# Tail of the feed-forward stage: last down-projection block, final RMS norm, and output transpose and store

A Trainium2 kernel in Tile, reviewed for correctness before it was run.

## The reference

~~~python
import jax, jax.numpy as jnp
from jax import lax
import numpy as np
D_MODEL = 2048
BATCH = 1
SEQ = 256
DEPTH = 1
GDN_HEADS = 8
GDN_DK = D_MODEL // 16
GDN_DV = D_MODEL // GDN_HEADS
GDN_QK = GDN_HEADS * GDN_DK
GDN_V = GDN_HEADS * GDN_DV
CONV_WIDTH = 4
RET_HEADS = 8
RET_DK = D_MODEL // 16
RET_DV = D_MODEL // RET_HEADS
RET_QK = RET_HEADS * RET_DK
RET_V = RET_HEADS * RET_DV
ROPE_BASE = 10000.0
CHUNK = 64
D_FF = ((8 * D_MODEL // 3 + 255) // 256) * 256
EPS = 1e-6
IN_SPLITS = (2 * GDN_QK + GDN_V, GDN_V, GDN_HEADS, GDN_HEADS,
             RET_QK, RET_QK, RET_V, RET_V, D_MODEL, D_MODEL)
N_IN = sum(IN_SPLITS)
kernel_name = "hybrid_gdn_retention_gated_merge"
def rmsnorm(x, w):
    xf = x.astype(jnp.float32)
    xf = xf * lax.rsqrt(jnp.mean(xf * xf, axis=-1, keepdims=True) + EPS)
    return xf.astype(x.dtype) * w
def group_norm_heads(o, w):
    mu = jnp.mean(o, axis=-1, keepdims=True)
    var = jnp.mean(jnp.square(o - mu), axis=-1, keepdims=True)
    return (o - mu) * lax.rsqrt(var + EPS) * w.reshape(o.shape[2], o.shape[3]).astype(jnp.float32)
def l2norm(x):
    return x * lax.rsqrt(jnp.sum(x * x, axis=-1, keepdims=True) + EPS)
def split_cols(p):
    offs = [int(o) for o in np.cumsum(IN_SPLITS)[:-1]]
    return jnp.split(p, offs, axis=-1)
def causal_conv(x, w):
    width, s = w.shape[0], x.shape[1]
    xp = jnp.pad(x, ((0, 0), (width - 1, 0), (0, 0)))
    out = xp[:, 0:s] * w[0]
    for j in range(1, width):
        out = out + xp[:, j:j + s] * w[j]
    return out
def rotary(x):
    d, s = x.shape[-1], x.shape[1]
    inv = ROPE_BASE ** (-jnp.arange(0, d, 2, dtype=jnp.float32) / d)
    ang = jnp.arange(s, dtype=jnp.float32)[:, None] * inv[None, :]
    cos = jnp.cos(ang)[None, :, None, :]
    sin = jnp.sin(ang)[None, :, None, :]
    x1, x2 = x[..., : d // 2], x[..., d // 2:]
    return jnp.concatenate([x1 * cos - x2 * sin, x2 * cos + x1 * sin], axis=-1)
def to_chunks(t):
    b, s, h, d = t.shape
    return t.reshape(b, s // CHUNK, CHUNK, h, d).transpose(0, 3, 1, 2, 4)
def to_chunks_scalar(t):
    b, s, h = t.shape
    return t.reshape(b, s // CHUNK, CHUNK, h).transpose(0, 3, 1, 2)
def from_scan(o):
    n, b, h, c, d = o.shape
    return o.transpose(1, 0, 3, 2, 4).reshape(b, n * c, h, d)
def gated_delta_rule(q, k, v, beta, g):
    c = q.shape[-2]
    incl = jnp.tril(jnp.ones((c, c), dtype=bool))
    strict = jnp.tril(jnp.ones((c, c), dtype=bool), -1)
    g = jnp.cumsum(g, axis=-1)
    decay = jnp.exp(jnp.where(incl, g[..., :, None] - g[..., None, :], -jnp.inf))
    kb = k * beta[..., None]
    a = jnp.where(strict, jnp.einsum('bhnid,bhnjd->bhnij', kb, k) * decay, 0.0)
    t = a + jnp.eye(c, dtype=a.dtype)
    u = lax.linalg.triangular_solve(t, v * beta[..., None], left_side=True, lower=True, unit_diagonal=True)
    w = lax.linalg.triangular_solve(t, kb * jnp.exp(g)[..., None], left_side=True, lower=True, unit_diagonal=True)
    attn = jnp.einsum('bhnid,bhnjd->bhnij', q, k) * decay
    def step(state, xs):
        q_c, k_c, u_c, w_c, g_c, attn_c = xs
        v_new = u_c - jnp.einsum('bhcd,bhde->bhce', w_c, state)
        o_c = (jnp.einsum('bhcd,bhde->bhce', q_c * jnp.exp(g_c)[..., None], state)
               + jnp.einsum('bhij,bhje->bhie', attn_c, v_new))
        g_last = g_c[..., -1:]
        state = (state * jnp.exp(g_last)[..., None]
                 + jnp.einsum('bhcd,bhce->bhde', k_c * jnp.exp(g_last - g_c)[..., None], v_new))
        return state, o_c
    b, h, _, _, dk = q.shape
    dv = v.shape[-1]
    s0 = jnp.zeros((b, h, dk, dv), jnp.float32)
    xs = tuple(jnp.moveaxis(z, 2, 0) for z in (q, k, u, w, g, attn))
    _, o = lax.scan(step, s0, xs)
    return from_scan(o)
def retention_chunked(q, k, v, log_gamma):
    c = q.shape[-2]
    pos = jnp.arange(c, dtype=jnp.float32)
    dist = pos[:, None] - pos[None, :]
    dmat = jnp.exp(jnp.where(dist >= 0, dist * log_gamma[:, None, None], -jnp.inf))
    scores = jnp.einsum('bhnid,bhnjd->bhnij', q, k) * dmat[:, None]
    intra = jnp.einsum('bhnij,bhnje->bhnie', scores, v)
    xi = jnp.exp((pos + 1.0) * log_gamma[:, None])[:, :, None]
    zeta = jnp.exp((c - 1.0 - pos) * log_gamma[:, None])[:, :, None]
    gamma_c = jnp.exp(c * log_gamma)[:, None, None]
    def step(state, xs):
        q_c, k_c, v_c = xs
        o_c = jnp.einsum('bhcd,bhde->bhce', q_c, state) * xi
        state = state * gamma_c + jnp.einsum('bhcd,bhce->bhde', k_c * zeta, v_c)
        return state, o_c
    b, h, _, _, dk = q.shape
    dv = v.shape[-1]
    s0 = jnp.zeros((b, h, dk, dv), jnp.float32)
    xs = tuple(jnp.moveaxis(z, 2, 0) for z in (q, k, v))
    _, inter = lax.scan(step, s0, xs)
    return from_scan(jnp.moveaxis(intra, 2, 0) + inter)
def setup_inputs(seed: int = 0) -> dict:
    key = jax.random.key(seed)
    ks = jax.random.split(key, 16)
    f32 = jnp.float32
    x = jax.random.normal(ks[0], (BATCH, SEQ, D_MODEL), f32)
    norm1_w = 1.0 + 0.02 * jax.random.normal(ks[1], (DEPTH, D_MODEL), f32)
    w_in = jax.random.normal(ks[2], (DEPTH, D_MODEL, N_IN), f32) * D_MODEL ** -0.5
    conv_w = jax.random.normal(ks[3], (DEPTH, CONV_WIDTH, 2 * GDN_QK + GDN_V), f32) * CONV_WIDTH ** -0.5
    a_log = jnp.log(jax.random.uniform(ks[4], (DEPTH, GDN_HEADS), f32, 1.0, 16.0))
    dt = jnp.exp(jax.random.uniform(ks[5], (DEPTH, GDN_HEADS), f32, float(np.log(1e-3)), float(np.log(1e-1))))
    dt_bias = dt + jnp.log(-jnp.expm1(-dt))
    gdn_norm_w = 1.0 + 0.02 * jax.random.normal(ks[6], (DEPTH, GDN_DV), f32)
    ret_norm_w = 1.0 + 0.02 * jax.random.normal(ks[7], (DEPTH, RET_V), f32)
    w_out = jax.random.normal(ks[8], (DEPTH, D_MODEL, D_MODEL), f32) * D_MODEL ** -0.5
    norm2_w = 1.0 + 0.02 * jax.random.normal(ks[9], (DEPTH, D_MODEL), f32)
    w_gate = jax.random.normal(ks[10], (DEPTH, D_MODEL, D_FF), f32) * D_MODEL ** -0.5
    w_up = jax.random.normal(ks[11], (DEPTH, D_MODEL, D_FF), f32) * D_MODEL ** -0.5
    w_down = jax.random.normal(ks[12], (DEPTH, D_FF, D_MODEL), f32) * D_FF ** -0.5
    norm_f_w = 1.0 + 0.02 * jax.random.normal(ks[13], (D_MODEL,), f32)
    return {"x": x, "norm1_w": norm1_w, "w_in": w_in, "conv_w": conv_w, "a_log": a_log,
            "dt_bias": dt_bias, "gdn_norm_w": gdn_norm_w, "ret_norm_w": ret_norm_w,
            "w_out": w_out, "norm2_w": norm2_w, "w_gate": w_gate, "w_up": w_up,
            "w_down": w_down, "norm_f_w": norm_f_w}
def reference(x, norm1_w, w_in, conv_w, a_log, dt_bias, gdn_norm_w, ret_norm_w,
              w_out, norm2_w, w_gate, w_up, w_down, norm_f_w):
    b, s, _ = x.shape
    f32 = jnp.float32
    log_gamma = jnp.log1p(-jnp.exp2(-5.0 - jnp.arange(RET_HEADS, dtype=f32)))
    h = x
    for l in range(DEPTH):
        u = rmsnorm(h, norm1_w[l])
        proj = u @ w_in[l]
        a_qkv, a_z, a_b, a_a, r_q, r_k, r_v, r_g, gate_a, gate_b = split_cols(proj)
        qkv = jax.nn.silu(causal_conv(a_qkv, conv_w[l])).astype(f32)
        q_a = l2norm(qkv[..., :GDN_QK].reshape(b, s, GDN_HEADS, GDN_DK)) * GDN_DK ** -0.5
        k_a = l2norm(qkv[..., GDN_QK:2 * GDN_QK].reshape(b, s, GDN_HEADS, GDN_DK))
        v_a = qkv[..., 2 * GDN_QK:].reshape(b, s, GDN_HEADS, GDN_DV)
        beta = jax.nn.sigmoid(a_b.astype(f32))
        g = -jnp.exp(a_log[l].astype(f32)) * jax.nn.softplus(a_a.astype(f32) + dt_bias[l].astype(f32))
        o_a = gated_delta_rule(to_chunks(q_a), to_chunks(k_a), to_chunks(v_a),
                               to_chunks_scalar(beta), to_chunks_scalar(g))
        o_a = rmsnorm(o_a, gdn_norm_w[l].astype(f32)) * jax.nn.silu(a_z.astype(f32).reshape(b, s, GDN_HEADS, GDN_DV))
        o_a = o_a.reshape(b, s, GDN_V).astype(x.dtype)
        q_b = rotary(r_q.astype(f32).reshape(b, s, RET_HEADS, RET_DK))
        k_b = rotary(r_k.astype(f32).reshape(b, s, RET_HEADS, RET_DK)) * RET_DK ** -0.5
        v_b = r_v.astype(f32).reshape(b, s, RET_HEADS, RET_DV)
        o_b = retention_chunked(to_chunks(q_b), to_chunks(k_b), to_chunks(v_b), log_gamma)
        o_b = group_norm_heads(o_b, ret_norm_w[l]).reshape(b, s, RET_V) * jax.nn.silu(r_g.astype(f32))
        o_b = o_b.astype(x.dtype)
        mixed = jax.nn.sigmoid(gate_a) * o_a + jax.nn.sigmoid(gate_b) * o_b
        h = h + mixed @ w_out[l]
        hn = rmsnorm(h, norm2_w[l])
        h = h + (jax.nn.silu(hn @ w_gate[l]) * (hn @ w_up[l])) @ w_down[l]
    return rmsnorm(h, norm_f_w)
_drawn_inputs = setup_inputs
def setup_inputs(seed=0):
    import zlib
    import numpy as np
    out = dict(_drawn_inputs(seed))
    spreads = {}
    factors = {'norm1_w': 3.097,
     'gdn_norm_w': 26.863,
     'ret_norm_w': 26.787,
     'norm2_w': 12.971,
     'norm_f_w': 7.703}
    for name, (base, spread) in spreads.items():
        noise = np.random.default_rng([zlib.crc32(name.encode()), seed]).standard_normal(out[name].shape)
        drawn = base * np.exp(spread * noise) if base else spread * noise
        out[name] = __import__('jax').numpy.asarray(drawn.astype(out[name].dtype))
    for name, factor in factors.items():
        out[name] = (out[name] * factor).astype(out[name].dtype)
    return out
~~~

## The kernel before

This version passed the check below.

Parts that the change does not touch are left out, as marked.

~~~python
from contextlib import ExitStack
import concourse.bass as bass
import concourse.tile as tile
from concourse import mybir
from concourse._compat import with_exitstack
F32 = mybir.dt.float32
F32R = mybir.dt.float32r
AF = mybir.ActivationFunctionType
ALU = mybir.AluOpType
P = 128
D = 2048
KT = D // P
S = 256
NC = S // P
EPS = 1e-6
DK = 128
NBLK = 4
PAIR = 0
NWARM = 10
HOLD, SUMS_AT = 2, 14
EARLY = 28
Q2 = 2
W_AT0, W_AT, W_TR0, W_TR = 6, 1, 5, 1
PAUSE_M, PAUSE_P = 2, 2
SP_BEFORE, SP_AFTER = 2, 1
SBLK = [(), (2, 3), (2, 3), (3,)]
SPOS = [(), ((7, 7), (16, 8)), ((6, 9), (15, 9)), ((10, 14),)]
SIDE = [(b, i) for b in range(NBLK) for i in SBLK[b]]
MAIN = [(b, i) for b in range(NBLK) for i in range(5) if i not in SBLK[b]]
MAN0 = 30
DLY, STEP = 1, 2
PARTS = [(0, 3), (3, 6), (6, 9), (9, 11)]
PLAIN = [0, 2, 5, 8, 10]
NGRP = 11
STD = [4 * g + i for g in PLAIN for i in range(4)]
SGRP = [4 * g for g in range(NGRP) if g not in PLAIN]
ROW = [([("group", 0), ("group", 2)], [1]), ([("down", 0), ("group", 5)], [3, 4]), ([("down", 1), ("group", 8)], [6, 7]),
       ([("down", 2, (0, 1, 2)), ("group", 10), ("down", 2, (3,))], [9]), ([("down", 3)], [])]
WBUFS = dict(raw=3, hi=2, lo=2)
T1B, T2B = 6, 2
AHEAD, AHEAD2, FETCH = 1, 2, 1
C_ID, C_U, C_L = 0, 128, 256
C_IC = 384
C_MK = C_IC + 32
C_COS = C_MK + 5 * 32
C_SIN = C_COS + S
C_END = C_SIN + S
# ... lines 48 to 52 left out
):
    nc = tc.nc
    V, A_, PE, G = nc.vector, nc.scalar, nc.tensor, nc.gpsimd
    PSUM = bass.MemoryType.PSUM
    con = ctx.enter_context(tc.tile_pool(name="con", bufs=1))
    wts = ctx.enter_context(tc.tile_pool(name="wts", bufs=2))
    act = ctx.enter_context(tc.tile_pool(name="act", bufs=1))
    pp = ctx.enter_context(tc.tile_pool(name="pp", bufs=2, space=PSUM))
    mx = ctx.enter_context(tc.tile_pool(name="mx", bufs=2, space=PSUM))
    sp = ctx.enter_context(tc.tile_pool(name="sp", bufs=4, space=PSUM))
    turns_of = {"unit": 0, "mix": 0}
    sp_free = []
    def ps_sums(name):
        return sp.tile([P, 512], F32, tag="sp", name=name)
    def ps_turn(who, pools, name):
        turns_of[who] += 1
        tag, pool = pools[turns_of[who] % len(pools)]
        return pool.tile([P, 512], F32, tag=tag, name=name)
    def sums_away():
        return unit[0] >= len(sp_free) or sp_free[unit[0]]
    def ps_mix(name):
        if first[0] and unit[0] < EARLY:
            return ps_turn("mix", [("mx", mx), ("pp", pp)], name)
# ... lines 76 to 97 left out
    def wtile(tag, name, dt=F32R):
        bufs = WBUFS[tag]
        if tag in more:
            pool, n = more[tag]
            n[0] += 1
            if n[0] % (bufs + 1) == 0:
                return pool.tile([P, 2048], dt, tag=tag, name=f"{tag}_{name}")
        return wts.tile([P, 2048], dt, tag=tag, name=f"{tag}_{name}", bufs=bufs)
# ... lines 106 to 140 left out
    def fetch_pair(src, raw):
# ... lines 142 to 145 left out
        V.tensor_tensor(out=rv[:, 7], in0=rv[:, 3], in1=rv[:, 6], op=ALU.subtract)
    def after(n, fn):
        events.setdefault(done[0] + n, []).append(fn)
    def chain(gen):
# ... lines 150 to 155 left out
        step()
    def run_units(upto=None):
        while unit[0] < (len(units) if upto is None else upto):
            i = unit[0]
# ... lines 160 to 171 left out
    def flush():
        while events:
            done[0] += 1
            for fn in events.pop(done[0], []):
                fn()
    def feature_major(src, nk, a, name, evac, joined=False):
        o = []
        def begin():
            o.append(ps_unit(f"ps_{name}")[:, :2 * S if joined else S])
        def products(hi, lo, k0, k1):
            for k in range(k0, k1):
                w = hi[:, k * P:(k + 1) * P]
                if joined:
                    PE.matmul(o[0], w, flat(a(k)), start=(k == 0), stop=(k == nk - 1), skip_group_check=True)
                    continue
                PE.matmul(o[0], w, a(k)[:, 0], start=(k == 0), stop=False)
                PE.matmul(o[0], w, a(k)[:, 1], start=False, stop=False)
            for k in range(k0, k1):
                PE.matmul(o[0][:, :S], lo[:, k * P:(k + 1) * P], a(k)[:, 0], start=False, stop=(k == nk - 1),
                          skip_group_check=joined)
        def compute(hi, lo):
            begin()
            g = nk if unit[0] != 3 or not first[0] else nk // Q2
            for k in range(0, nk, g):
                products(hi, lo, k, k + g)
            evac(o[0])
        compute.steps = begin, products, lambda: evac(o[0])
        units.append((src, nk * P, name, compute))
    def start_pair(before):
        c = [units[i][3].steps for i in range(2)]
        for i in range(2):
            fetched.append(wtile("raw", units[i][2], F32))
            parts.append((wtile("hi", units[i][2]), wtile("lo", units[i][2])))
            loaded.append(parts[i])
        for q in range(4):
            before(q)
            r = slice(512 * q, 512 * q + 512)
            for i in range(2):
                nc.sync.dma_start(fetched[i][:, r], units[i][0][:, r])
                split_part(i, r)
        def both(*_):
# ... lines 213 to 219 left out
        w = parts[:2]
        units[0] = units[0][:3] + (lambda hi, lo: None,)
        units[1] = units[1][:3] + (both,)
    def flat(t):
        return t.rearrange("p a b -> p (a b)")
    def token_major(src, uh, ul, name, evac, bank):
        pst = []
        def part(kg):
            def compute(hi, lo):
                if kg == 0:
                    pst.extend(bank(f"ps_{name}_{c}") for c in range(NC))
                for c in range(NC):
                    for j in range(4):
                        k = kg * 4 + j
                        w = hi[:, j * 512:(j + 1) * 512]
                        PE.matmul(pst[c], uh[:, k, c * P:(c + 1) * P], w, start=(k == 0), stop=False)
                        PE.matmul(pst[c], ul[:, k, c * P:(c + 1) * P], w, start=False, stop=False)
                for c in range(NC):
                    for j in range(4):
                        k = kg * 4 + j
                        PE.matmul(pst[c], uh[:, k, c * P:(c + 1) * P], lo[:, j * 512:(j + 1) * 512],
                                  start=False, stop=(k == KT - 1))
                if kg == 3:
                    evac(pst)
            return compute
        for kg in range(4):
            units.append((src[kg], 2048, f"{name}_{kg}", part(kg)))
    def token_major_tiles(src, operand, groups, name, evac, bank, by_chunk=False):
        pst = []
        def part(i, g):
            def compute(hi, lo):
                uh, ul = operand(g)
                last = i == len(groups) - 1
                if i == 0:
                    pst.extend(bank(f"ps_{name}_{c}") for c in range(NC))
                def products(c, w, x, start, stop):
                    w = w.rearrange("p (f k n) -> p k f n", f=4, k=4)
                    for k in range(4):
                        for q, u in enumerate(x):
                            PE.matmul(pst[c], u[:, k, c * P:(c + 1) * P], w[:, k],
                                      start=(start and k == 0 and q == 0), stop=(stop and k == 3))
                for c in range(NC):
                    products(c, hi, (uh, ul), i == 0, False)
                    if by_chunk and last:
                        products(c, lo, (uh,), False, True)
                        evac(c, pst[c])
                if by_chunk and last:
                    return
                for c in range(NC):
                    products(c, lo, (uh,), False, last)
                if last:
                    for c in range(NC):
                        evac(c, pst[c])
            return compute
        for i, g in enumerate(groups):
            units.append((src(g).rearrange("f p n -> p f n"), 2048, f"{name}_{i}", part(i, g)))
    def strassen(src, x, zt, name, then, before=None):
        ah, al, sh, sl = x
        T = []
        def lhs(h):
            def a(j, k, c):
                return (ah if h else al)[:, 2 * j + k, c * P:(c + 1) * P]
            def m(j, i):
                return (sh if h else sl)[:, j, i]
            return (
                (lambda j: a(j, 0, 0), 0, 2, 0),
                (lambda j: a(j, 1, 0), 2, 0, 0),
                (lambda j: a(j, 1, 1), 6, 1, 0),
                (lambda j: m(j, 0), 3, 3, 0),
                (lambda j: m(j, 1), 5, 0, 1),
                (lambda j: m(j, 2), 4, 2, 1),
                (lambda j: m(j, 3), 1, 1, 1),
            )
        def part(j):
            def compute(hi, lo):
                if j == 0:
                    T.extend(ps_sums(f"pst_{name}_{i}") for i in range(4))
                for w, h in ((hi, True), (hi, False), (lo, True)):
                    for op, slot, bank, half in lhs(h):
                        PE.matmul(T[bank][:, half * S:(half + 1) * S], op(j), w[:, slot * 256:(slot + 1) * 256],
                                  start=(j == 0 and w is hi and h and half == 0),
                                  stop=(j == KT // 2 - 1 and w is lo), skip_group_check=True)
                if j == KT // 2 - 1:
                    if before:
# ... lines 304 to 308 left out
        def finish():
            Z, s1 = zt(name)
            A_.activation(s1, T[2][:, 0:S], AF.Copy)
            V.tensor_tensor(out=Z[:, 0:2], in0=two(T[0]), in1=s1.unsqueeze(1).to_broadcast([P, 2, S]), op=ALU.add)
            V.tensor_tensor(out=Z[:, 2], in0=T[2][:, S:], in1=Z[:, 1], op=ALU.add)
            V.tensor_tensor(out=Z[:, 3:5], in0=T[3][:, 0:S].unsqueeze(1).to_broadcast([P, 2, S]), in1=Z[:, 1:3],
                            op=ALU.add)
            V.tensor_tensor(out=Z[:, 2:4], in0=two(T[1]), in1=Z[:, 2:4], op=ALU.add)
            then((Z[:, 0:4:3], Z[:, 2:5:2]))
        return [(src[j], PAIR, f"{name}_{j}", part(j)) for j in range(KT // 2)]
    def token_sums(hw, sm, shq, slq):
        A = hw.rearrange("p (a b) t -> p a b t", a=2)
        a11, a21, a12, a22 = A[:, :, 0, 0:P], A[:, :, 0, P:S], A[:, :, 1, 0:P], A[:, :, 1, P:S]
        V.tensor_tensor(out=sm[:, :, 0], in0=a21, in1=a22, op=ALU.add)
        V.tensor_tensor(out=sm[:, :, 2], in0=a21, in1=a11, op=ALU.subtract)
        V.tensor_tensor(out=sm[:, :, 1], in0=sm[:, :, 0], in1=a11, op=ALU.subtract)
        V.tensor_tensor(out=sm[:, :, 3], in0=a12, in1=sm[:, :, 1], op=ALU.subtract)
        def fl4(t):
            return t.rearrange("p a b t -> p (a b t)")
        A_.activation(fl4(shq), fl4(sm), AF.Copy)
        V.tensor_tensor(out=fl4(slq), in0=fl4(sm), in1=fl4(shq).bitcast(F32), op=ALU.subtract)
    def spread(main, other, lead=1, tail=0):
        out, k = [], 0
        span = max(len(main) - lead - tail, 1)
        for i, u in enumerate(main):
            out.append(u)
            upto = min(len(other), max(0, (i + 1 - lead) * len(other) // span)) if i + 1 > lead else 0
            while k < upto:
                out.append(other[k])
                k += 1
        return out + other[k:]
    w1s = con.tile([P, KT], F32, name="w1s")
    cs = con.tile([P, C_END], F32, name="cs")
    ident = cs[:, C_ID:C_ID + P]
    uincl = cs[:, C_U:C_U + P]
    lstr = cs[:, C_L:C_L + P]
    ones = con.tile([P, P], F32, name="ones")
    V.memset(ones, 1.0)
    wz = wts.tile([P, 2048], F32R, tag="lo", name="wz", bufs=WBUFS["lo"])
    V.memset(wz[:, 0:512].bitcast(F32), 0.0)
    A_.activation(wz[:, 512:1024], wz[:, 0:512].bitcast(F32), AF.Copy)
    pz = ps_mix("pz")
    for i in range(NWARM):
        PE.matmul(pz, wz[:, 512:640], wz[:, 512:1024], start=True, stop=True)
    mhalf = con.tile([P, 16], F32, name="mhalf")
# ... lines 354 to 356 left out
    def rms_scale(ss, r, name):
        t = con.tile([P, NC], F32, tag="rms_t", name=f"rms_{name}")
# ... lines 359 to 361 left out
        dg = con.tile([P, NC, P], F32, tag="rms_d", name=f"dg_{name}")
# ... lines 363 to 366 left out
    u2 = act.tile([P, KT, 2, S], F32R, tag="a0", name="u2")
    uh, ul = u2[:, :, 0], u2[:, :, 1]
    xs = act.tile([P, KT, S], F32, tag="a2", name="xs")
    xq = act.tile([P, KT, S], F32, tag="a3", name="xq")
    mm = {}
    mix = tc.tile_pool(name="mix", bufs=1)
    mixp = mix.__enter__()
    def t1(name, n=S):
        return mixp.tile([P, 260], F32, tag="t1", name=name, bufs=T1B)[:, :n]
    def t2(name):
        return mixp.tile([P, 512], F32, tag="t2", name=name, bufs=T2B)
    def mt(shape, tag, name, dt=F32):
        return mixp.tile(shape, dt, tag=tag, name=name)
    rstd_t = mixp.tile([P, NC], F32, name="rstd_t")
    rstd_b = mixp.tile([P, S], F32, name="rstd_b")
    Ei = mixp.tile([P, NBLK, 4, P], F32, name="Ei")
    usl = mixp.tile([P, KT // 2, 4, P], F32R, name="usl")
    beta = mixp.tile([P, NC, 8], F32, name="beta")
    eg = mixp.tile([P, NC, 8], F32, name="eg")
    neg = mixp.tile([P, NC, 8], F32, name="neg")
    el = mixp.tile([P, NC, 8], F32, name="el")
    cvw = mixp.tile([P, 32, 4], F32, name="cvw")
    gws = mixp.tile([P, S], F32, name="gws")
    def halves(t):
        return t.rearrange("p (a b) -> p a b", a=2)
    def z_tiles(name):
        return mt([P, 5, S], "Z", f"Z_{name}"), t1(f"s1_{name}")
    def v4(ps, n=P):
        return ps[:, :4 * n].rearrange("p (a b) -> p a b", a=4)
    def cb4(off, n):
        return cs[:, off:off + n].unsqueeze(1).to_broadcast([P, 4, n])
    def conv_unit(b, i, name, dst, then):
        def evac(o):
            if done[0] <= HOLD + 1:
                after(HOLD + 1 - done[0], lambda: finish(o))
# ... lines 402 to 422 left out
    def new_parts(i):
        mm[i] = act.tile([P, KT // 2, 2, S], F32R, tag=f"a{2 + i}", name=f"m{i}")
# ... lines 425 to 435 left out
    def sums_of_u():
        mm["ush"] = act.tile([P, KT // 2, 4, P], F32R, tag="a3", name="ush")
# ... lines 438 to 450 left out
    def block(b):
        hs = slice(2 * b, 2 * b + 2)
        T = {}
# ... lines 454 to 473 left out
        def head_dst(kind, h):
# ... lines 475 to 478 left out
            return dst
        def head_then(nxt=None, wait=1):
            def then(d):
                if nxt:
                    after(wait, nxt)
            return then
        def triangle():
# ... lines 486 to 533 left out
            MT = T["MT"] = mt([P, 4, P], "MT", f"MT_{b}")
# ... lines 535 to 537 left out
            Q = mt([P, 4, 32], "Pc", f"Q_{b}")
# ... lines 539 to 550 left out
            R = mt([P, 4, 32], "R", f"R_{b}")
            RT = mt([P, 4, 32], "RT", f"RT_{b}")
# ... lines 553 to 665 left out
        def rot_evac(i):
            def evac(ps):
                o = t1(f"ro_{b}_{i}")
                A_.activation(o, ps[:, S:], AF.Copy)
# ... lines 670 to 683 left out
        def scores():
            rot = T["rot"]
            sc = T["sc"]
            for h in range(2):
# ... lines 688 to 690 left out
                V.tensor_tensor(out=sc[:, h], in0=ps[:, 0:3 * P], in1=sc[:, h], op=ALU.mult)
        def rv_evac(pst):
            vr = T["vr"] = mt([P, NC, 512], "rv", f"vr_{b}")
            for c in range(NC):
# ... lines 695 to 727 left out
        def gate_evac(i, which, silu):
            def evac(pst):
                if which + "_done" not in T:
                    after(1, lambda: evac(pst))
# ... lines 732 to 736 left out
                else:
                    run(pst)
            def run(pst):
                o = T[which]
                for c in range(NC):
# ... lines 742 to 759 left out
        def merge(j):
# ... lines 761 to 769 left out
            if b // 2 not in mm:
                if j == 0:
                    mm["wait"] = flat(mt([P, 5, S], "Z", "wait"))
                A_.activation(mm["wait"][:, 512 * j:512 * j + 512], ps, AF.Copy)
                return
            hv, lv = merged_parts(b, j)
# ... lines 776 to 855 left out
    def decay():
# ... lines 857 to 869 left out
        for c in range(NC):
            V.tensor_scalar(out=ab[:, c], in0=pab[:, c * 16:(c + 1) * 16], scalar1=rstd_t[:, c:c + 1],
                            scalar2=None, op0=ALU.mult)
        av = mt([P, NC, 8], "av", "av")
        V.tensor_tensor(out=av, in0=ab[:, :, 8:16], in1=dt8.unsqueeze(1).to_broadcast([P, NC, 8]), op=ALU.add)
        A_.activation(beta, ab[:, :, 0:8], AF.Sigmoid)
        ea = mt([P, 8], "ea", "ea")
# ... lines 877 to 879 left out
        tex = mt([P, NC, 8], "tex", "tex")
        A_.activation(tex, tabs, AF.Exp, scale=-1.0)
        tln = mt([P, NC, 8], "tln", "tln")
        A_.activation(tln, tex, AF.Ln, bias=1.0)
        sp = mt([P, NC, 8], "sp", "sp")
        gt = mt([P, NC, 8], "gt", "gt")
        V.scalar_tensor_tensor(out=sp, in0=av, scalar=0.0, in1=tln, op0=ALU.max, op1=ALU.add)
        V.scalar_tensor_tensor(out=gt, in0=sp, scalar=-1.0, in1=ea.unsqueeze(1).to_broadcast([P, NC, 8]),
                               op0=ALU.mult, op1=ALU.mult)
        gflat = gt.rearrange("p c h -> p (c h)")
        yield
        pe_ = ps_mix("pe")
        PE.matmul(pe_[:, 0:16], uincl, gflat, start=True, stop=True)
        PE.matmul(pe_[:, 16:32], lstr, gflat, start=True, stop=True)
        A_.activation(eg.rearrange("p c h -> p (c h)"), pe_[:, 0:16], AF.Exp)
        A_.activation(el.rearrange("p c h -> p (c h)"), pe_[:, 16:32], AF.Exp)
        V.tensor_scalar(out=neg, in0=eg, scalar1=-1.0, scalar2=None, op0=ALU.mult)
        for b in range(NBLK):
            pd = ps_mix(f"pd_{b}")
            lg = v4(t2(f"lg_{b}"))
            for p in range(4):
                c, h = p // 2, 2 * b + p % 2
                V.tensor_scalar(out=lg[:, p], in0=lstr, scalar1=gt[:, c, h:h + 1], scalar2=None, op0=ALU.mult)
                PE.matmul(pd[:, p * P:(p + 1) * P], lg[:, p], uincl, start=True, stop=True)
            A_.activation(flat(Ei[:, b]), pd, AF.Exp)
            V.tensor_tensor(out=Ei[:, b], in0=Ei[:, b], in1=uincl.unsqueeze(1).to_broadcast([P, 4, P]), op=ALU.mult)
    events.setdefault(SUMS_AT, []).append(lambda: chain(sums_of_u()))
    events.setdefault(HOLD + 1, []).insert(0, squares)
    events.setdefault(HOLD + 1, []).insert(1, lambda: (input_norm(), after(1, lambda: chain(decay()))))
    run_units()
    flush()
    mix.__exit__(None, None, None)
    units.clear()
    loaded.clear()
    fetched.clear()
    parts.clear()
    events.clear()
    done[0] = unit[0] = 0
    first[0] = False
    with tc.tile_pool(name="ffn", bufs=1) as ffn:
        for tag in WBUFS:
            more[tag] = ffn, [0]
        hT = ffn.tile([P, 24, S], F32, tag="f", name="hT")
        for q in range(2):
            nc.scalar.dma_start(hT[:, 8 * q:8 * q + 8], xT[:, 8 * q:8 * q + 8])
        w2s = ffn.tile([P, KT], F32, name="w2s")
        nc.scalar.dma_start(w2s, w2)
        wfs = ffn.tile([P, KT], F32, name="wfs")
        nc.scalar.dma_start(wfs, wf)
        h2 = act.tile([P, KT, 2, S], F32R, tag="a0", name="h2")
        hh, hl = h2[:, :, 0], h2[:, :, 1]
        sh = act.tile([P, KT // 2, 4, P], F32R, tag="a2", name="sh")
        sl = act.tile([P, KT // 2, 4, P], F32R, tag="a3", name="sl")
        y = ffn.tile([P, NC, D], F32, name="y")
        rt2 = ffn.tile([P, NC], F32, name="rt2")
        sq = [ffn.tile([P, NC, 4], F32, name=f"sq{i}") for i in range(2)]
        def two(t):
            return t.rearrange("p (a b) -> p a b", a=2)
        def square(i, c, q, src):
            junk = ffn.tile([P, 512], F32, tag="jk", name=f"jk{i}_{c}_{q}")
            A_.activation(junk, src, AF.Square, accum_out=sq[i][:, c, q:q + 1])
        def rstd(i, r, cs_):
            n = f"{i}_{cs_.start}"
            w = cs_.stop - cs_.start
            t = ffn.tile([P, NC], F32, tag="rq", name=f"rq{n}", bufs=2)[:, :w]
            V.tensor_reduce(out=t, in_=sq[i][:, cs_], axis=mybir.AxisListType.X, op=ALU.add)
            V.tensor_scalar(out=t, in0=t, scalar1=1.0 / D, scalar2=EPS, op0=ALU.mult, op1=ALU.add)
            G.tensor_tensor(out=r[:, cs_], in0=t, in1=mhalf[:, :w], op=ALU.pow)
        def wo_evac(f):
            def evac(o):
                for i in range(2):
                    V.tensor_tensor(out=hT[:, f], in0=o[:, i * S:(i + 1) * S], in1=hT[:, f], op=ALU.add)
                A_.activation(hh[:, f], hT[:, f], AF.Copy, scale=w2s[:, f:f + 1])
                V.scalar_tensor_tensor(out=hl[:, f], in0=hT[:, f], scalar=w2s[:, f:f + 1], in1=hh[:, f].bitcast(F32),
                                       op0=ALU.mult, op1=ALU.subtract)
                if f % 4 == 3:
                    after(1, lambda: turn_h(f // 4))
                    after(2 if f == KT - 1 else 1, lambda: sums_of_h(f // 4))
            return evac
        def turn_h(q):
            for c in range(NC):
                ps = ps_mix(f"py_{q}_{c}")
                for j in range(4):
                    PE.transpose(out=ps[:, j * P:(j + 1) * P], in_=hT[:, 4 * q + j, c * P:(c + 1) * P], identity=ident)
                A_.activation(y[:, c, 512 * q:512 * q + 512], ps, AF.Copy)
                square(0, c, q, ps)
            if q == 3:
                after(1, lambda: rstd(0, rt2, slice(0, NC)))
        def sums_of_h(q):
            hw = ffn.tile([P, 5, S], F32, tag="Z", name=f"hw{q}")[:, 0:4]
            for j in range(4):
                A_.activation(hw[:, j], hT[:, 4 * q + j], AF.Copy, scale=w2s[:, 4 * q + j:4 * q + j + 1])
            sm = ffn.tile([P, 2, 4, P], F32, tag="sg", name=f"sm{q}", bufs=2)
            r = slice(2 * q, 2 * q + 2)
            token_sums(hw, sm, sh[:, r], sl[:, r])
        def z_tiles(name):
            return ffn.tile([P, 5, S], F32, tag="Z", name=f"Z_{name}"), \
                ffn.tile([P, S], F32, tag="s1", name=f"s1_{name}")
        fhl = {}
        downs, turns, turned = [0], [], []
        part_of = {g: pi for pi, (g0, g1) in enumerate(PARTS) for g in range(g0, g1)}
        last = len(PARTS) - 1
        def get_f(pi):
            if pi not in fhl:
                if pi == last:
                    t = act.tile([P, 16, S], F32R, tag="a3", name=f"f{pi}")
                else:
                    t = ffn.tile([P, 24, S], F32R, tag="f", name=f"f{pi}")
                n = 4 * (PARTS[pi][1] - PARTS[pi][0])
                fhl[pi] = t[:, :n], t[:, n:2 * n]
            return fhl[pi]
        def may_turn(g):
            pi = part_of[g]
            return sides_left[0] == 0 if pi == last else downs[0] >= pi
        def run_turns():
            for g, fn in list(turns):
                if may_turn(g):
                    turns.remove((g, fn))
                    after(1, fn)
        def group(g):
            H = {}
            def gate(c, z):
                if c == 0:
                    H["sg"] = ffn.tile([P, 4, S], F32, tag="sg", name=f"sg_g{g}", bufs=2)
                v = H["sg"][:, 2 * c:2 * c + 2]
                A_.activation(v, z, AF.Silu, scale=rt2[:, c:c + 1])
            def up(c, z):
                v = H["sg"][:, 2 * c:2 * c + 2]
                V.scalar_tensor_tensor(out=v, in0=z, scalar=rt2[:, c:c + 1], in1=v, op0=ALU.mult, op1=ALU.mult)
                if c == NC - 1:
                    if may_turn(g):
                        after(1, turn)
                    else:
                        turns.append((g, turn))
            def turn():
                fh, fl = get_f(part_of[g])
                sg = H["sg"].rearrange("p a b -> p (a b)")
                for m in range(2):
                    ps = ps_unit(f"ptr_g{g}_{m}")
                    for i in range(2):
                        f = (2 * m + i) * P
                        for c in range(NC):
                            PE.transpose(out=ps[:, i * S + c * P:i * S + (c + 1) * P],
                                         in_=sg[:, 2 * c * S + f:2 * c * S + f + P], identity=ident)
                    j = 4 * (g - PARTS[part_of[g]][0]) + 2 * m
                    A_.activation(flat(fh[:, j:j + 2]), ps, AF.Copy)
                    V.tensor_tensor(out=flat(fl[:, j:j + 2]), in0=ps, in1=flat(fh[:, j:j + 2]).bitcast(F32),
                                    op=ALU.subtract)
                turned.append(g)
            return gate, up
        def plain_group(g):
            i = 4 * PLAIN.index(g)
            for w, n, fn in zip((wgate, wup), "gu", group(g)):
                token_major_tiles(lambda q, w=w: w[i:i + 4, :, 512 * q:512 * q + 512],
                                  lambda q: (hh[:, 4 * q:4 * q + 4], hl[:, 4 * q:4 * q + 4]), range(4), f"w{n}{g}",
                                  lambda c, ps, fn=fn: after(1 + c, lambda: fn(c, two(ps))), ps_unit)
        sides_left = [0]
        def strassen_group(g):
            def then(fn, up):
                def run(Z):
                    for c in range(NC):
                        after(c * STEP, lambda c=c: fn(c, Z[c]))
                    if up:
                        sides_left[0] -= 1
                        run_turns()
                return run
            sides_left[0] += 1
            i, (gate, up) = SGRP.index(4 * g), group(g)
            return (strassen(wst[i, 0], (hh, hl, sh, sl), z_tiles, f"sg{g}", then(gate, False)) +
                    strassen(wst[i, 1], (hh, hl, sh, sl), z_tiles, f"su{g}", then(up, True)))
        def down(pi, blocks=range(4)):
            g0, g1 = PARTS[pi]
            def operand(g):
                assert g in turned, (g, turned)
                return tuple(t[:, 4 * (g - g0):4 * (g - g0) + 4] for t in fhl[pi])
            def evac(q):
                def add(c, ps):
                    v = y[:, c, 512 * q:512 * q + 512]
                    V.tensor_tensor(out=v, in0=ps, in1=v, op=ALU.add)
                    if pi == last:
                        square(1, c, q, v)
                def fn(c, ps):
                    if pi == last and q == 3:
                        add(c, ps)
                        rstd(1, rtf, slice(c, c + 1))
                        if c == 0:
                            V.tensor_scalar(out=y[:, c], in0=y[:, c], scalar1=rtf[:, c:c + 1], scalar2=None, op0=ALU.mult)
                        else:
                            V.tensor_scalar(out=dgf, in0=ident, scalar1=rtf[:, c:c + 1], scalar2=None, op0=ALU.mult)
                        return
                    after(1 if pi == last else 1 + c, lambda: add(c, ps))
                    if q == 3 and c == NC - 1:
                        downs[0] += 1
                        run_turns()
                return fn
            for q in blocks:
                token_major_tiles(lambda g, q=q: wdown[4 * q:4 * q + 4, :, 512 * g:512 * g + 512], operand,
                                  range(g0, g1), f"wd{pi}_{q}", evac(q), ps_unit, by_chunk=(pi == last and q == 3))
        def listed(make):
            n = len(units)
            make()
            got = units[n:]
            del units[n:]
            return got
        rtf = ffn.tile([P, NC], F32, name="rtf")
        dgf = ffn.tile([P, P], F32, name="dgf")
        for f in range(KT):
            feature_major(wout[f], KT, lambda k: mm[k // 8][:, k % 8], f"wo{f}", wo_evac(f), joined=True)
        for mains, sides in ROW:
            main = listed(lambda: [(plain_group if kind == "group" else down)(*n) for kind, *n in mains])
            units.extend(spread(main, sum((strassen_group(g) for g in sides), []), 0, 3))
        find_free()
        load_next()
        with tc.issue_after(mm["last"]):
            load_next()
        run_units(MAN0)
        with tc.manual_schedule(engines={nc.vector.engine}):
            run_units()
            flush()
            oT = act.tile([P, KT, S], F32, tag="a2", name="oT")
            for c in range(NC):
                for q in range(4):
                    ps = ps_sums(f"po_{c}_{q}")
                    for j in range(4):
                        f = 4 * q + j
                        r, v = slice(j * P, (j + 1) * P), y[:, c, f * P:(f + 1) * P]
                        if c == 0:
                            PE.transpose(out=ps[:, r], in_=v, identity=ident)
                        else:
                            PE.matmul(ps[:, r], v, dgf, start=True, stop=True)
                    t = slice(c * P, (c + 1) * P)
                    if c == 0 and q % 2:
                        for f in range(4 * q, 4 * q + 4):
                            A_.activation(oT[:, f, t], ps[:, (f % 4) * P:(f % 4 + 1) * P], AF.Copy, scale=wfs[:, f:f + 1])
                    else:
                        V.tensor_tensor(out=oT[:, 4 * q:4 * q + 4, t], in0=v4(ps),
                                        in1=wfs[:, 4 * q:4 * q + 4].unsqueeze(2).to_broadcast([P, 4, P]), op=ALU.mult)
                    nc.sync.dma_start(out[:, 4 * q:4 * q + 4, t], oT[:, 4 * q:4 * q + 4, t])
def _constants():
    import numpy as np
    i = np.arange(P)
    cst = np.zeros((P, C_END), np.float32)
    cst[:, C_ID:C_ID + P] = np.eye(P)
    cst[:, C_U:C_U + P] = i[:, None] <= i[None, :]
    cst[:, C_L:C_L + P] = i[:, None] > i[None, :]
    r, j = (i % 32)[:, None], np.arange(32)[None, :]
    cst[:, C_IC:C_IC + 32] = r == j
    def level(r, j, s):
        return (r // (2 * s) == j // (2 * s)) & ((r // s) % 2 == 1) & ((j // s) % 2 == 0)
    cst[:, C_MK:C_MK + 32] = level(j, r, 1)
    for lv in range(1, 5):
        cst[:, C_MK + 32 * lv:C_MK + 32 * lv + 32] = level(r, j, 1 << lv)
    inv = (np.float32(10000.0) ** (-np.arange(0, DK, 2, dtype=np.float32) / np.float32(DK))).astype(np.float32)
    ang = (np.arange(S, dtype=np.float32)[None, :] * inv[:, None]).astype(np.float32).astype(np.float64)
    cst[:64, C_COS:C_COS + S] = np.cos(ang)
    cst[64:, C_COS:C_COS + S] = np.cos(ang)
    cst[:64, C_SIN:C_SIN + S] = np.sin(ang)
    cst[64:, C_SIN:C_SIN + S] = -np.sin(ang)
    lg = np.log1p(-np.exp2(-5.0 - np.arange(8)))
    t = np.arange(S)
    dist = t[None, :] - t[:, None]
    dm = np.where(dist >= 0, np.exp(np.maximum(dist, 0)[None] * lg[:, None, None]), 0.0) * DK ** -0.5
    dm = np.concatenate([dm[:, :P, :], dm[:, P:, P:]], axis=2)
    dm = dm.reshape(NBLK, 2, P, 3 * P).transpose(0, 2, 1, 3)
    return cst, np.ascontiguousarray(dm.astype(np.float32))
def kernel(**inputs):
# ... lines 1146 to 1151 left out
    def cols(w, idx):
        k, n = w.shape[0] // P, w.shape[1] // P
        t = w.reshape(k, P, n, P).transpose(2, 1, 0, 3).reshape(n, P, k * P)
        return t if idx is None else t[idx]
    def pairs(ws):
        t = np.stack(ws, axis=1).reshape(KT // 2, 2, P, len(ws), 2, 256)
        t = np.stack([t[:, i, :, :, j] for i, j in ((0, 1), (0, 0), (1, 1), (1, 0))], axis=3)
        return t.transpose(2, 0, 1, 3, 4).reshape(len(ws), KT // 2, P, 1024)
    def groups(w):
        return pairs([w[:, g * P:g * P + 512] for g in SGRP])
    def vec(w):
# ... lines 1163 to 1166 left out
    ret = [[8 + 2 * b, 9 + 2 * b, 2 * b, 2 * b + 1] for b in range(NBLK)]
    tg = cols(w_in[:, :4096], None)
    tr = cols(w_in[:, 6160:8208], None)
    wqk = np.concatenate([np.concatenate([tg[gdn[b]], tr[ret[b]]]) for b in range(NBLK)])
    def tm(b, i):
# ... lines 1172 to 1179 left out
    ops = dict(
        xT=x.T.reshape(KT, P, S).transpose(1, 0, 2), wab=wab, wqk=wqk, wtm=wtm, wsm=wsm,
        wout=cols(a["w_out"][0], None), wgate=cols(a["w_gate"][0], STD), wup=cols(a["w_up"][0], STD),
        wst=np.stack([groups(a["w_gate"][0]), groups(a["w_up"][0])], axis=1),
        wdown=cols(a["w_down"][0], None), w1=vec(a["norm1_w"]), w2=vec(a["norm2_w"]), wf=vec(a["norm_f_w"]),
        convw=conv, alog=rep(a["a_log"]), dtb=rep(a["dt_bias"]), gnw=rep(a["gdn_norm_w"]),
        rnw=rep(a["ret_norm_w"]), cst=cst, dmat=dmat,
    )
    nc = bacc.Bacc("TRN2", target_bir_lowering=False, num_devices=1)
    arrays, args = {}, []
    for name, v in ops.items():
        v = np.ascontiguousarray(v)
        arrays[f"in_{name}_dram"] = v
        args.append(nc.dram_tensor(f"in_{name}_dram", v.shape, mybir.dt.from_np(v.dtype), kind="ExternalInput").ap())
    args.append(nc.dram_tensor("out_0_dram", (P, KT, S), F32, kind="ExternalOutput").ap())
# ... lines 1195 to 1200 left out
~~~

## The change

The change shortens the end of the kernel by moving most of the final transpose under the last down-projection. Each 512-column quarter of `y` is transposed and weighted by `wfs` as soon as its sums are complete. The per-token factor is applied afterwards in feature-major layout, through a PSUM tile holding `rtf` broadcast by a ones-matmul. The last block runs its two weight groups chunk by chunk, so that chunk 0 finishes early, and the mean square is pre-summed over the first three quarters.

~~~diff
--- before.py
+++ after.py
@@ -244,12 +244,12 @@
             return compute
         for kg in range(4):
             units.append((src[kg], 2048, f"{name}_{kg}", part(kg)))
     def token_major_tiles(src, operand, groups, name, evac, bank, by_chunk=False):
-        pst = []
+        pst, kept = [], []
         def part(i, g):
             def compute(hi, lo):
-                uh, ul = operand(g)
+                kept.append((hi, lo, operand(g), i == 0))
                 last = i == len(groups) - 1
                 if i == 0:
                     pst.extend(bank(f"ps_{name}_{c}") for c in range(NC))
                 def products(c, w, x, start, stop):
@@ -257,20 +257,25 @@
                     for k in range(4):
                         for q, u in enumerate(x):
                             PE.matmul(pst[c], u[:, k, c * P:(c + 1) * P], w[:, k],
                                       start=(start and k == 0 and q == 0), stop=(stop and k == 3))
-                for c in range(NC):
-                    products(c, hi, (uh, ul), i == 0, False)
-                    if by_chunk and last:
-                        products(c, lo, (uh,), False, True)
+                if by_chunk and i == len(groups) - 2:
+                    return
+                if by_chunk and last:
+                    for c in range(NC):
+                        for n, (hi, lo, x, start) in enumerate(kept):
+                            products(c, hi, x, start, False)
+                            products(c, lo, x[:1], False, n == len(kept) - 1)
                         evac(c, pst[c])
-                if by_chunk and last:
-                    return
-                for c in range(NC):
-                    products(c, lo, (uh,), False, last)
-                if last:
+                else:
                     for c in range(NC):
-                        evac(c, pst[c])
+                        products(c, hi, kept[0][2], i == 0, False)
+                    for c in range(NC):
+                        products(c, lo, kept[0][2][:1], False, last)
+                    if last:
+                        for c in range(NC):
+                            evac(c, pst[c])
+                kept.clear()
             return compute
         for i, g in enumerate(groups):
             units.append((src(g).rearrange("f p n -> p f n"), 2048, f"{name}_{i}", part(i, g)))
     def strassen(src, x, zt, name, then, before=None):
@@ -944,8 +949,37 @@
             t = ffn.tile([P, NC], F32, tag="rq", name=f"rq{n}", bufs=2)[:, :w]
             V.tensor_reduce(out=t, in_=sq[i][:, cs_], axis=mybir.AxisListType.X, op=ALU.add)
             V.tensor_scalar(out=t, in0=t, scalar1=1.0 / D, scalar2=EPS, op0=ALU.mult, op1=ALU.add)
             G.tensor_tensor(out=r[:, cs_], in0=t, in1=mhalf[:, :w], op=ALU.pow)
+        def sums_so_far():
+            V.tensor_reduce(out=rtp, in_=sq[1][:, :, 0:3], axis=mybir.AxisListType.X, op=ALU.add)
+            V.tensor_scalar(out=rtp, in0=rtp, scalar1=1.0 / D, scalar2=EPS, op0=ALU.mult, op1=ALU.add)
+        def rstd_last(c):
+            t = ffn.tile([P, NC], F32, tag="rq", name=f"rql{c}", bufs=2)[:, :1]
+            V.tensor_scalar(out=t, in0=sq[1][:, c, 3:4], scalar1=1.0 / D, scalar2=rtp[:, c:c + 1], op0=ALU.mult,
+                            op1=ALU.add)
+            G.tensor_tensor(out=rtf[:, c:c + 1], in0=t, in1=mhalf[:, :1], op=ALU.pow)
+            V.tensor_scalar(out=dgf[:, c], in0=ident, scalar1=rtf[:, c:c + 1], scalar2=None, op0=ALU.mult)
+        def turn_y(q, c):
+            if not oT:
+                oT.append(act.tile([P, KT, S], F32, tag="a2", name="oT"))
+            ps = ps_sums(f"po_{c}_{q}")
+            for j in range(4):
+                f = 4 * q + j
+                PE.transpose(out=ps[:, j * P:(j + 1) * P], in_=y[:, c, f * P:(f + 1) * P], identity=ident)
+            for j in range(4):
+                f = 4 * q + j
+                A_.activation(oT[0][:, f, c * P:(c + 1) * P], ps[:, j * P:(j + 1) * P], AF.Copy, scale=wfs[:, f:f + 1])
+        def scale_y(c):
+            pb = ps_mix(f"rbf_{c}")
+            PE.matmul(pb[:, 0:P], ones, dgf[:, c], start=True, stop=True)
+            t = slice(c * P, (c + 1) * P)
+            for q in range(4):
+                o = oT[0][:, 4 * q:4 * q + 4, t]
+                V.tensor_tensor(out=o, in0=o, in1=pb[:, 0:P].unsqueeze(1).to_broadcast([P, 4, P]), op=ALU.mult)
+                (nc.sync, nc.scalar)[q % 2].dma_start(out[:, 4 * q:4 * q + 4, t], o)
+        oT = []
+        rtp = ffn.tile([P, NC], F32, name="rtp")
         def wo_evac(f):
             def evac(o):
                 for i in range(2):
                     V.tensor_tensor(out=hT[:, f], in0=o[:, i * S:(i + 1) * S], in1=hT[:, f], op=ALU.add)
@@ -1060,15 +1094,19 @@
                         square(1, c, q, v)
                 def fn(c, ps):
                     if pi == last and q == 3:
                         add(c, ps)
-                        rstd(1, rtf, slice(c, c + 1))
+                        rstd_last(c)
                         if c == 0:
-                            V.tensor_scalar(out=y[:, c], in0=y[:, c], scalar1=rtf[:, c:c + 1], scalar2=None, op0=ALU.mult)
-                        else:
-                            V.tensor_scalar(out=dgf, in0=ident, scalar1=rtf[:, c:c + 1], scalar2=None, op0=ALU.mult)
+                            after(1, lambda: turn_y(3, 0))
+                            after(1, lambda: scale_y(0))
                         return
                     after(1 if pi == last else 1 + c, lambda: add(c, ps))
+                    if pi == last and c == NC - 1:
+                        for i in range(NC):
+                            after(1 if q == 2 else 2, lambda i=i: turn_y(q, i))
+                        if q == 2:
+                            after(1, sums_so_far)
                     if q == 3 and c == NC - 1:
                         downs[0] += 1
                         run_turns()
                 return fn
@@ -1081,9 +1119,9 @@
             got = units[n:]
             del units[n:]
             return got
         rtf = ffn.tile([P, NC], F32, name="rtf")
-        dgf = ffn.tile([P, P], F32, name="dgf")
+        dgf = ffn.tile([P, NC, P], F32, name="dgf")
         for f in range(KT):
             feature_major(wout[f], KT, lambda k: mm[k // 8][:, k % 8], f"wo{f}", wo_evac(f), joined=True)
         for mains, sides in ROW:
             main = listed(lambda: [(plain_group if kind == "group" else down)(*n) for kind, *n in mains])
@@ -1095,27 +1133,10 @@
         run_units(MAN0)
         with tc.manual_schedule(engines={nc.vector.engine}):
             run_units()
             flush()
-            oT = act.tile([P, KT, S], F32, tag="a2", name="oT")
-            for c in range(NC):
-                for q in range(4):
-                    ps = ps_sums(f"po_{c}_{q}")
-                    for j in range(4):
-                        f = 4 * q + j
-                        r, v = slice(j * P, (j + 1) * P), y[:, c, f * P:(f + 1) * P]
-                        if c == 0:
-                            PE.transpose(out=ps[:, r], in_=v, identity=ident)
-                        else:
-                            PE.matmul(ps[:, r], v, dgf, start=True, stop=True)
-                    t = slice(c * P, (c + 1) * P)
-                    if c == 0 and q % 2:
-                        for f in range(4 * q, 4 * q + 4):
-                            A_.activation(oT[:, f, t], ps[:, (f % 4) * P:(f % 4 + 1) * P], AF.Copy, scale=wfs[:, f:f + 1])
-                    else:
-                        V.tensor_tensor(out=oT[:, 4 * q:4 * q + 4, t], in0=v4(ps),
-                                        in1=wfs[:, 4 * q:4 * q + 4].unsqueeze(2).to_broadcast([P, 4, P]), op=ALU.mult)
-                    nc.sync.dma_start(out[:, 4 * q:4 * q + 4, t], oT[:, 4 * q:4 * q + 4, t])
+            turn_y(3, 1)
+            scale_y(1)
 def _constants():
     import numpy as np
     i = np.arange(P)
     cst = np.zeros((P, C_END), np.float32)
~~~

## The check

The check is the build for the chip, then a run in the instruction-level simulator with its race detector on. The run must end, and the outputs must be finite and agree with the reference within bounds. The ways it can end:

A. it passes
B. a data race: two accesses to the same memory (SBUF, PSUM or DRAM) that nothing orders, a PSUM bank conflict among them
C. a semaphore race: a wait that different increments can meet, or an increment or clear that is not ordered with a wait and can change what the wait sees
D. deadlock or hang: instructions wait on each other for ever, whether the build finds the cycle, the simulator stops, or the run times out
E. NaN or inf turns up in an output or on the way
F. wrong values: finite, but they differ from the reference by more than the check allows
G. a read of memory that was never written or still holds another tile's data, or an access out of bounds
H. the build refuses the kernel: no space, an operand or instruction that the hardware rules do not allow, or a check of the builder such as low-precision accumulation
I. the chip stops the program with an error

## The review, before the run

**Deferred weights (`kept`).** `by_chunk` holds only for `pi == last and q == 3`, where `PARTS[3] = (9, 11)` gives two groups. Unit i=0 stores `hi, lo` and returns; unit i=1 replays both. These are the last two units of the last row, so no later `wtile` needs their slots. `hi` and `lo` have 2+1 slots each, and the last three units need at most three. On the ordinary path `kept.clear()` runs every time, so `kept[0]` is always the current unit.

**Accumulation flags.** For each chunk the order is hi(0), lo(0), hi(1), lo(1). `start` is true only for the first matmul of hi(0), and `stop` only for k=3 of lo(1). Each bank has one group and every matmul writes all 512 columns. Safe.

**Event order.** Number the eight last units d to d+7.
- q=0 evacuates at d+1, adds at d+2 and turns at d+3.
- q=1 adds at d+4 and turns at d+5.
- q=2 queues both adds, both turns and `sums_so_far` at d+6, in that order.
- q=3 runs at d+7 and reads `rtp`, which is already written.
- `flush` runs `turn_y(3, 0)` then `scale_y(0)`; `turn_y(3, 1)` and `scale_y(1)` follow.

All eight (q, c) pairs are turned before their scaling and each is stored once. Earlier parts' adds to `y` come earlier in the code.

**`oT` in tag "a2", one slot.** The previous holder is `sh`, read last by Strassen products. The last of those is side group 9 in row 3, before any `down(3)` unit. The first write of `oT` can wait for that release without a cycle.

**PSUM slots under the fixed Vector order.** `po_*` takes its slots from "sp" (4 slots). Worst case, with every unit tile in "sp": b0, b1 are live when c0, c1 are written, which makes four. Each `po` tile is released by ScalarE copies within its own `turn_y`. The tiles requested in the deferred unit are first written one unit later, so they hold nothing meanwhile. Program order is feasible, so the Vector order closes no cycle. `rbf_0` and `rbf_1` fit "mx" and "sp", one in each.

**Vector chain.** add, square (ScalarE), `rstd_last`, pow (GpSimd), `dgf`: each wait is on earlier work. "rq" has two slots for `rql0` and `rql1`. The two `dgf[:, c]` slices are now separate, so chunk 1 does not overwrite the diagonal that chunk 0 still needs.

**Numerics.** `ones.T @ dgf[:, c]` gives `rtf[n]` in column n on every partition, which matches token-on-free `oT`. `sq3/D + (sum of three/D + EPS)` equals the old expression up to rounding. `tensor_scalar` mixes an immediate with a `[P, 1]` pointer; the Trainium skill's page on DVE scalar operands describes an immediate beside another scalar.

**Operand rules.** `scale_y` has one PSUM input and one SBUF input. The in-place output matches its SBUF input. Only `pb[:, 0:P]` is written and read. The DMAs read SBUF and write disjoint parts of `out`; Tile orders them after the multiply.

**Least trusted: SBUF space.** Per partition, before the change:
- `wts`: 7 × 8192 = 57344 bytes.
- `act`: 65536 bytes.
- `ffn`: 24576 (extra weights) + 24576 (f) + 16384 (y) + 2048 + 5120 + 1024 + 8192 + about 832 = 82752 bytes.
- Visible `con`: about 6048 bytes.

That is about 211680. The Trainium skill's SBUF page leaves about 208 KiB, or about 212,800 bytes, after the descriptor scratch. `dgf` adds 512 and `rtp` adds 32 padded, giving about 212224. This fits by about 600 bytes, unless the omitted lines hold another constant tile of roughly 1 KiB. The omitted lines around `mhalf` and `rms_scale` are few and look like loads and arithmetic, so overflow is unlikely.

Chances: A 83, B 2, C 1, D 4, E 1, F 2, G 1, H 5, I 1.

Forecast: A

## The result

The version passed the check. It also gave the right result on a Trainium2 chip.

## An earlier try

An earlier version of this change read memory that it had not written, or went out of bounds:

~~~text
RuntimeError: Attempt to read data for sbuf tensor rtp_7635 (id: 930) accessed memory that's potentially conflicting with
  - jk_3_1_0_7351 (line 375, id: 889)
~~~

From that version to this one:

~~~diff
--- before.py
+++ after.py
@@ -239,43 +239,48 @@
                         k = kg * 4 + j
                         PE.matmul(pst[c], uh[:, k, c * P:(c + 1) * P], lo[:, j * 512:(j + 1) * 512],
                                   start=False, stop=(k == KT - 1))
                 if kg == 3:
                     evac(pst)
             return compute
         for kg in range(4):
             units.append((src[kg], 2048, f"{name}_{kg}", part(kg)))
     def token_major_tiles(src, operand, groups, name, evac, bank, by_chunk=False):
-        pst = []
+        pst, kept = [], []
         def part(i, g):
             def compute(hi, lo):
-                uh, ul = operand(g)
+                kept.append((hi, lo, operand(g), i == 0))
                 last = i == len(groups) - 1
                 if i == 0:
                     pst.extend(bank(f"ps_{name}_{c}") for c in range(NC))
                 def products(c, w, x, start, stop):
                     w = w.rearrange("p (f k n) -> p k f n", f=4, k=4)
                     for k in range(4):
                         for q, u in enumerate(x):
                             PE.matmul(pst[c], u[:, k, c * P:(c + 1) * P], w[:, k],
                                       start=(start and k == 0 and q == 0), stop=(stop and k == 3))
-                for c in range(NC):
-                    products(c, hi, (uh, ul), i == 0, False)
-                    if by_chunk and last:
-                        products(c, lo, (uh,), False, True)
+                if by_chunk and i == len(groups) - 2:
+                    return
+                if by_chunk and last:
+                    for c in range(NC):
+                        for n, (hi, lo, x, start) in enumerate(kept):
+                            products(c, hi, x, start, False)
+                            products(c, lo, x[:1], False, n == len(kept) - 1)
                         evac(c, pst[c])
-                if by_chunk and last:
-                    return
-                for c in range(NC):
-                    products(c, lo, (uh,), False, last)
-                if last:
+                else:
                     for c in range(NC):
-                        evac(c, pst[c])
+                        products(c, hi, kept[0][2], i == 0, False)
+                    for c in range(NC):
+                        products(c, lo, kept[0][2][:1], False, last)
+                    if last:
+                        for c in range(NC):
+                            evac(c, pst[c])
+                kept.clear()
             return compute
         for i, g in enumerate(groups):
             units.append((src(g).rearrange("f p n -> p f n"), 2048, f"{name}_{i}", part(i, g)))
     def strassen(src, x, zt, name, then, before=None):
         ah, al, sh, sl = x
         T = []
         def lhs(h):
             def a(j, k, c):
                 return (ah if h else al)[:, 2 * j + k, c * P:(c + 1) * P]
@@ -1092,21 +1097,21 @@
                         add(c, ps)
                         rstd_last(c)
                         if c == 0:
                             after(1, lambda: turn_y(3, 0))
                             after(1, lambda: scale_y(0))
                         return
                     after(1 if pi == last else 1 + c, lambda: add(c, ps))
                     if pi == last and c == NC - 1:
                         for i in range(NC):
-                            after(2, lambda i=i: turn_y(q, i))
+                            after(1 if q == 2 else 2, lambda i=i: turn_y(q, i))
                         if q == 2:
-                            after(2, sums_so_far)
+                            after(1, sums_so_far)
                     if q == 3 and c == NC - 1:
                         downs[0] += 1
                         run_turns()
                 return fn
             for q in blocks:
                 token_major_tiles(lambda g, q=q: wdown[4 * q:4 * q + 4, :, 512 * g:512 * g + 512], operand,
                                   range(g0, g1), f"wd{pi}_{q}", evac(q), ps_unit, by_chunk=(pi == last and q == 3))
         def listed(make):
             n = len(units)
~~~

## Which parts matter

Each of these was run through the same check:

- the change without its part at lines 1099 to 1117 (from `oT = act.tile([P, KT, S], F32, tag="a2", name="oT")`) of the kernel before: was refused by the build ("AssertionError: matmul output free dimension mismatch: expected 256 (rhs free dimension), but got 128 /   line 1234, in kernel: kernel_body(tc, *args) /   line 1147, in kernel_body: PE.matmul(ps[:, r], v, dgf, start=True, stop=True)")

## Why

**The partial sum `rtp`.** This is the place that the earlier try's failure points to.

- `sums_so_far` writes `rtp`. `rstd_last` reads it as `scalar2=rtp[:, c:c + 1]`, in the evacuation of the last block.
- Count the last eight units as d to d+7, two per block. Block q=2 evacuates in d+5 and block q=3 in d+7.
- In the passing version `after(1, sums_so_far)` is due in d+6, one unit before the reader is traced.
- The earlier try had `after(2, sums_so_far)`, which falls on d+7. The simulator then reported a read of `rtp` conflicting with `jk_3_1_0`.
- In that file line 375 appears to be the return of `t1`, in the closed "mix" pool. The read therefore met bytes left by an older tile, because nothing had yet written `rtp`.
- Tile derives an order from accesses in traced order, so it cannot make a read wait for a write traced after it. Here it is the place in the event list that keeps the order.
- The failure implies that events due in a unit run after that unit's compute. The loop in `run_units` that would show this is left out.

Within d+6 the list order matters too. The two `add` events are queued first, then the two `turn_y`, then `sums_so_far`. The squares and the sums into `y` therefore precede their readers.

**The postponed weight group.** The earlier try did not yet have the deferral. Both versions evacuate q=3 in the last unit, so by reading the code the deferral does not move the reader of `rtp`. The change of delay alone was not run.

The deferral is sound because `kept.append((hi, lo, operand(g), i == 0))` stores the start flag with its own group. Had the replay used the current `i == 0`, no matmul of that group would have started the accumulation. It could then have added to old sums (not run). The weights of the block's two units must live at once, and "hi" and "lo" each have three slots, two in `wts` and one in `ffn`.

**Scaling after the transpose.**

- `y` is no longer scaled in place, so `turn_y` always transposes raw sums and the factor is applied once, in `scale_y`.
- `PE.matmul(pb[:, 0:P], ones, dgf[:, c], ...)` places `rtf` of token n in column n of every partition. That matches `oT`, whose last axis is the token.
- For chunk 0, `turn_y(3, 0)` is queued before `scale_y(0)`. Chunk 1 follows `flush()` in the same order, so each quarter of `oT` is written before it is multiplied and stored.
- Leaving the old in-place multiply of `y[:, 0]` would have applied the factor twice to the fourth quarter (not run).

**`dgf` per chunk.** The diagonal for chunk 1 is traced in d+7, before `scale_y(0)` in the flush. With one shared tile, chunk 1 would overwrite the diagonal that chunk 0 still needs (not run). The run without the new tail was refused because the old `PE.matmul(ps[:, r], v, dgf, ...)` met the wider tile: "expected 256 (rhs free dimension), but got 128". It shows only that those two parts belong together.

**Space and slots.** The build accepted the SBUF layout, and the run ended. That covers the "a2" slot passing from `sh` to `oT`, and the four "sp" banks under the fixed Vector order. The margin in the PSUM slots is not shown, because `ps_unit` is left out.

## On a chip

A simulator pass leaves open what depends on the state the chip starts from: the Trainium skill's page on PSUM says that written-bits persist between kernels, and here the last block's accumulation for each chunk opens with a start matmul that covers its whole PSUM tile. This version also gave the right result on a Trainium2 chip, so the values are settled for that run; timing is not shown.

## The review in hindsight

The forecast was right. The step that carried it was the unit-by-unit event order: "q=2 queues both adds, both turns and `sums_so_far` at d+6" and "q=3 runs at d+7 and reads `rtp`, which is already written". The earlier try, with a delay of two, broke exactly there.

The review did not say how thin that margin is. By its own numbering a delay of two lands in d+7, the reader's unit. It then depends on whether events run before or after that unit's compute. The review named SBUF space as the least trusted place and gave G 1. The traced order of `sums_so_far` is kept by a bare integer, and the waits that Tile adds follow that traced order. The space estimate was consistent with the outcome, since the build accepted the layout.

The closing of `kept`, the accumulation flags, the separate `dgf` slices and the ones-matmul all held. The claim about PSUM slots agreed with the run, though the pool rotation behind it could not be read.

## What to carry to other kernels

When work is traced through delayed callbacks, number the units and place each first write and each read on that scale; automatic dependency tracking cannot order a read that is traced before its write. Where both fall in the same unit, find out whether callbacks run before or after the unit's own work. When an accumulation group is postponed and replayed, check that its start flag and operands were stored with it, and that its buffers have slots for the longer life.
